# A change to a kernel

A Trainium2 kernel in raw Bass. Each change is traced through the code before it is run; then its result is given, and at the end why.

## The inputs

From the reference program:

~~~python
D_MODEL = 1024
BATCH = 1
SEQ = 512
DEPTH = 2
EPS = 1e-6
ROPE_THETA = 10000.0
NEG = -1e30
TINY = 1e-30
Q_BLOCK = 128
NSA_HEADS = 8
NSA_KV_GROUPS = 2
NSA_HEAD_DIM = 64
CMP_BLOCK = 32
CMP_STRIDE = 16
CMP_HIDDEN = 4 * NSA_HEAD_DIM
SLC_BLOCK = 64
SLC_TOPK = 16
N_LOCAL_FORCED = 2
FORCE_BONUS = 1e4
SLC_Q_BLOCK = 64
WINDOW = 512
MLA_HEADS = 8
MLA_Q_LORA = 256
MLA_KV_LORA = 128
MLA_NOPE = 64
MLA_ROPE = 32
MLA_V = 64
D_FF = 4 * D_MODEL
NSA_Q_COLS = NSA_HEADS * NSA_HEAD_DIM
NSA_KV_COLS = 2 * NSA_KV_GROUPS * NSA_HEAD_DIM
NSA_GATE_COLS = 3 * NSA_HEADS
IN_SPLITS = (NSA_Q_COLS, NSA_KV_COLS, NSA_KV_COLS, NSA_KV_COLS, NSA_GATE_COLS,
             MLA_Q_LORA, MLA_KV_LORA, MLA_ROPE, D_MODEL, D_MODEL)
IN_COLS = sum(IN_SPLITS)
kernel_name = 'hybrid_nsa_mla_gated_block'
_gather_bg = jax.vmap(jax.vmap(lambda t, i: t[i]))
_drawn_inputs = setup_inputs
def setup_inputs(seed: int = 0) -> dict:
    key = jax.random.key(seed)
    ks = jax.random.split(key, 20)
    L = DEPTH
    hd = NSA_HEAD_DIM
    def nrm(k, shape, scale):
        return jax.random.normal(k, shape, jnp.float32) * scale
    def gain(k, shape):
        return 1.0 + nrm(k, shape, 0.02)
    return {
        'x': nrm(ks[0], (BATCH, SEQ, D_MODEL), 1.0),
        'attn_norm': gain(ks[1], (L, D_MODEL)),
        'w_in': nrm(ks[2], (L, D_MODEL, IN_COLS), D_MODEL ** -0.5),
        'cmp_pe': nrm(ks[3], (L, 2, CMP_BLOCK, hd), 0.1),
        'cmp_w1': nrm(ks[4], (L, 2, CMP_BLOCK * hd, CMP_HIDDEN), (CMP_BLOCK * hd) ** -0.5),
        'cmp_w2': nrm(ks[5], (L, 2, CMP_HIDDEN, hd), CMP_HIDDEN ** -0.5),
        'nsa_w_o': nrm(ks[6], (L, NSA_Q_COLS, D_MODEL), NSA_Q_COLS ** -0.5),
        'mla_q_norm': gain(ks[7], (L, MLA_Q_LORA)),
        'mla_kv_norm': gain(ks[8], (L, MLA_KV_LORA)),
        'mla_w_uq': nrm(ks[9], (L, MLA_Q_LORA, MLA_HEADS * (MLA_NOPE + MLA_ROPE)), MLA_Q_LORA ** -0.5),
        'mla_w_ukv': nrm(ks[10], (L, MLA_KV_LORA, MLA_HEADS * (MLA_NOPE + MLA_V)), MLA_KV_LORA ** -0.5),
        'mla_w_o': nrm(ks[11], (L, MLA_HEADS * MLA_V, D_MODEL), (MLA_HEADS * MLA_V) ** -0.5),
        'w_out': nrm(ks[12], (L, D_MODEL, D_MODEL), D_MODEL ** -0.5),
        'mlp_norm': gain(ks[13], (L, D_MODEL)),
        'w_up': nrm(ks[14], (L, D_MODEL, D_FF), D_MODEL ** -0.5),
        'w_down': nrm(ks[15], (L, D_FF, D_MODEL), D_FF ** -0.5),
        'final_norm': gain(ks[16], (D_MODEL,)),
    }
def setup_inputs(seed=0):
    import zlib
    import numpy as np
    out = dict(_drawn_inputs(seed))
    spreads = {}
    factors = {'attn_norm': 8.0,
     'cmp_pe': 2.711,
     'mla_q_norm': 8.0,
     'mla_kv_norm': 8.0,
     'final_norm': 2.846}
    for name, (base, spread) in spreads.items():
        noise = np.random.default_rng([zlib.crc32(name.encode()), seed]).standard_normal(out[name].shape)
        drawn = base * np.exp(spread * noise) if base else spread * noise
        out[name] = jnp.asarray(drawn.astype(out[name].dtype))
    for name, factor in factors.items():
        out[name] = (out[name] * factor).astype(out[name].dtype)
    return out
~~~

## The kernel

This version passes the check below. Parts that the changes do not touch are left out, as marked.

~~~python
from contextlib import ExitStack
import concourse.bass as bass
from concourse import mybir
F32 = mybir.dt.float32
R32 = mybir.dt.float32r
BF16 = mybir.dt.bfloat16
ACT = mybir.ActivationFunctionType
ALU = mybir.AluOpType
AX = mybir.AxisListType
P = 128
L = 2
S = 512
# ... lines 13 to 136 left out
class Chain:
    def __init__(self, eng, sem):
        self.eng, self.sem, self.n = eng, sem, 0
    def restart(self):
        self.eng.sem_clear(self.sem)
        self.n = 0
    def mark(self, ins):
        ins.then_inc(self.sem, 1)
        self.n += 1
    def wait(self):
        self.eng.wait_ge(self.sem, self.n)
def build(nc, units, units_n, params, x_in, tables, cf32, cmasks, gates_dram, out):
    ctx = ExitStack()
    with ctx:
# ... lines 151 to 154 left out
        def sem(name):
            return ctx.enter_context(nc.semaphore(name))
# ... lines 157 to 169 left out
        on = sb("on", [P, 2, 3, S], R32)
        vblk = sb("vblk", [P, 2, 4, P], R32)
        F = sb("F", [P, 8, S], F32)
# ... lines 173 to 178 left out
        constb = sb("constb", [P, 3, P], BF16)
# ... lines 180 to 204 left out
        identb, causal = constb[:, 0, :], constb[:, 1, :]
        cmask = constb[:, 2, :].rearrange("p (q n) -> p q n", q=QT)
# ... lines 207 to 213 left out
        def sems(*names):
            return [sem(n) for n in names]
        eps = small[:, 0, 16:17]
        tbf = E[:, 3:5, :].rearrange("p a n -> p (a n)")
        half_out = [E[:, 4, :], E[:, 5, :], Y[:, 0, :], Y[:, 1, :], rs[:, :], kpe[:, :], E[:, 0, :], E[:, 1, :]]
        final = [F[:, 4, :], F[:, 5, :], F[:, 6, :], F[:, 7, :], F[:, 0, :], F[:, 1, :], Y[:, 0, :], Y[:, 1, :]]
        def wslot(u):
            return narrow[:, SN[u] % 2] if u in SN else wsplit[:, BN[u] % 2]
        def staged(u):
            return stage_n[:, SN[u] % 2, :] if u in SN else stage[:, BN[u] % 2, :]
        def split_begins(eng, l, u, f=0):
            if u in SN:
                eng.wait_ge(s_wn[SN[u] % 2], l * (8 * NS) + (SN[u] // 2 + 1) * 16)
            else:
                eng.wait_ge(s_w[BN[u] % 2], l * (8 * NB) + f * (16 * KT) + (BN[u] // 2 + 1) * 16)
            eng.wait_ge(s_wused, l * NU + f * U_QUARTER + (earlier(u) + 1 + WUSED0))
        def split_rounded(eng, l, u, f=0):
            if u in SN:
                eng.wait_ge(s_whin, l * NS + (SN[u] + 1))
            else:
                eng.wait_ge(s_whi, l * NB + f * U_QUARTER + (BN[u] + 1))
        def split_done(eng, l, u, f=0):
            if u in SN:
                eng.wait_ge(s_wlon[SN[u] % 2], l * (NS // 2) + (SN[u] // 2 + 1))
            else:
                eng.wait_ge(s_wlo[BN[u] % 2], l * (NB // 2) + f * KT + (BN[u] // 2 + 1))
        def g_tile(t):
            return PS[BANK[t]]
        def last_tile(n):
            return PS[LAST_BANKS[n % 4]]
        def b_tile(m):
            return (SB + TP)[m % 4]
        def pt_view(slot, c, qt):
            if qt < 3:
                t = PT[:, slot, c, 0:QT * PT_STEP].rearrange("p (k n) -> p k n", n=PT_STEP)
                return t[:, 0:qt + 1, qt * P:(qt + 1) * P]
            t = PT[:, slot, c, P:P + QT * PT_STEP].rearrange("p (k n) -> p k n", n=PT_STEP)
            return t[:, 0:QT, 2 * P:3 * P]
        def tp_view(i, qt):
            return TP[i][:, 0:(qt + 1) * P].rearrange("p (k n) -> p k n", n=P)
        def closes(j):
            t, e, br, qt = JOBS[j]
            if qt > 0 or (j < NSA_NJ and br == 0):
                return None
            return (0 if j < NSA_NJ else HEADS) + 2 * t + e
        def o_place(n, c):
            tile, half = n // 2, slice(64 * (n % 2), 64 * (n % 2) + 64)
            return on[half, c, tile, :] if tile < 3 else xg[half, c, tile, :]
        def prob(j, w):
            return F[:, PROB_ROWS[j % len(PROB_ROWS)], 0:w]
        s_const, s_init = sems("s_const", "s_init")
        s_params = sem("s_params")
        s_x = sems("s_x0", "s_x1", "s_x2", "s_x3")
        s_w = sems("s_w0", "s_w1")
        s_wn = sems("s_wn0", "s_wn1")
        s_whi, s_whin = sems("s_whi", "s_whin")
        s_wlon = sems("s_wlon0", "s_wlon1")
        s_wlo = sems("s_wlo0", "s_wlo1")
        s_wused = sem("s_wused")
        s_first = sem("s_first")
# ... lines 274 to 280 stand in the diff
        s_cosd, s_rot, s_roped = sems("s_cosd", "s_rot", "s_roped")
        s_rhi, s_rlo, s_kl = sems("s_rhi", "s_rlo", "s_kl")
        s_vhi, s_vlo = sems("s_vhi", "s_vlo")
        s_cc, s_tb, s_tbhi, s_tblo = sems("s_cc", "s_tb", "s_tbhi", "s_tblo")
        s_tgT, s_tg, s_gt = sems("s_tgT", "s_tg", "s_gt")
        s_pe1, s_swap, s_kpe = sems("s_pe1", "s_swap", "s_kpe")
        s_csq, s_cms, s_crms, s_cdiag, s_cspread = sems("s_csq", "s_cms", "s_crms", "s_cdiag", "s_cspread")
        s_cf, s_chi, s_clo = sems("s_cf", "s_chi", "s_clo")
        s_ty = sem("s_ty")
        s_gst = sems("s_gst0", "s_gst1")
        s_ald = sems("s_ald0", "s_ald1")
        s_gld = sems("s_gld0", "s_gld1", "s_gld2", "s_gld3")
        s_hcp, s_hsum, s_ht, s_hs = sems("s_hcp", "s_hsum", "s_ht", "s_hs")
        s_hT, s_hThi = sems("s_hT", "s_hThi")
        s_kchi = sem("s_kchi")
        s_cs, s_cmax, s_cexp, s_cw = sems("s_cs", "s_cmax", "s_cexp", "s_cw")
        s_cT, s_cThi = sems("s_cT", "s_cThi")
        s_scores, s_max, s_exp, s_rsum, s_scl = sems("s_scores", "s_max", "s_exp", "s_rsum", "s_scl")
        s_trans, s_phi, s_plo = sems("s_trans", "s_phi", "s_plo")
        s_pv = sem("s_pv")
        s_ohi, s_ofree, s_olo = sems("s_ohi", "s_ofree", "s_olo")
        s_mready, s_mhi, s_mlo = sems("s_mready", "s_mhi", "s_mlo")
        s_mab, s_mg, s_mghi, s_mglo = sems("s_mab", "s_mg", "s_mghi", "s_mglo")
        s_hsq, s_hhi, s_hlo = sems("s_hsq", "s_hhi", "s_hlo")
        s_fin, s_out = sems("s_fin", "s_out")
        s_stand = sem("s_stand")
        s_carry = sem("s_carry")
        s_dvec = sem("s_dvec")
        block = ctx.enter_context(nc.Block())
        @block.sync
        def _(sp):
            def load(n, eng_slot):
                sp.dma_start(stage[:, eng_slot, :], units[bass.ds(n, 1)].rearrange("o p n -> (o p) n")).then_inc(s_w[eng_slot], 16)
            def load_narrow(n, slot):
                sp.dma_start(stage_n[:, slot, :], units_n[bass.ds(n, 1)].rearrange("o p n -> (o p) n")).then_inc(s_wn[slot], 16)
            for slot in range(2):
                if slot == 1:
                    sp.wait_ge(s_x[2], 16)
                sp.dma_start(stage[:, slot, :], units[slot]).then_inc(s_w[slot], 16)
            sp.wait_ge(s_x[3], 16)
            for slot in range(2):
                sp.dma_start(stage_n[:, slot, :], units_n[slot]).then_inc(s_wn[slot], 16)
            with sp.Fori(0, L) as l:
                for u in range(U_MLP):
                    if u == U_OUT:
                        sp.wait_ge(s_wused, l * NU + (U_OUT + WUSED0))
                        for slot in range(2):
                            load_narrow(l * NS + (NS + slot), slot)
                    if u in BN:
                        split_done(sp, l, u)
                        load(l * NB + (BN[u] + 2), BN[u] % 2)
                    elif SN[u] < NS - 2:
                        split_done(sp, l, u)
                        load_narrow(l * NS + (SN[u] + 2), SN[u] % 2)
                with sp.Fori(0, QUARTERS * KT) as i:
                    for y in range(2):
                        b = BN[U_MLP] + y
                        sp.wait_ge(s_wlo[b % 2], l * (NB // 2) + i + (b // 2 + 1))
                        load(l * NB + i * 2 + (b + 2), b % 2)
# ... lines 340 to 347 left out
        def _(pool):
            pool.dma_start(par_all[:, :], params).then_inc(s_params, 16)
            pool.memset(ones[:, :], 1.0).then_inc(s_init, 1)
            pool.memset(vblk[:, :, :, :].bitcast(F32), 0.0).then_inc(s_init, 1)
            pool.wait_ge(s_x[1], 16)
            pool.dma_start(constf[:, :, :], cf32).then_inc(s_const, 16)
            pool.dma_start(F[:, 4, 0:3 * P].rearrange("p (c n) -> p c n", c=3), cmasks).then_inc(s_const, 16)
            pool.dma_start(rope[:, :, :], tables).then_inc(s_const, 16)
            pool.wait_ge(s_const, 48)
            with pool.Fori(0, L) as l:
                def key_rest(br):
                    pool.wait_ge(s_rhi, l * 6 + (br + 1))
                    for gr in range(2):
                        src = F[64 * gr:64 * gr + 64, 4 + (br + 1) % 2, :]
# ... lines 362 to 380 left out
                def output_rest(n, scaled):
# ... lines 382 to 384 left out
                    pool.tensor_tensor(o_place(n, 1), F[half_, 5, :], F[half_, 4, :], ALU.add)\
# ... lines 386 to 436 left out
                def load_late_gate(m):
# ... lines 438 to 442 left out
                    pool.dma_start(F[:, m % 4, :], gates_dram[KT + m]).then_inc(s_gld[m % 4], 16)
                for m in range(4):
                    load_late_gate(m)
                for m in range(KT):
# ... lines 447 to 451 left out
                    pool.tensor_tensor(H[:, 1, m, :], F[:, 6 + m % 2, :], H[:, 0, m, :], ALU.subtract).then_inc(s_mglo, 1)
                with pool.Fori(0, QUARTERS) as f:
                    for m in range(KT):
# ... lines 455 to 457 left out
                        pool.tensor_tensor(F[:, m % 2, :], Y[:, m % 2, :], Y[:, m % 2, :], ALU.mult)\
                            .then_inc(s_hsq, 1)
        @block.scalar
        def _(act):
# ... lines 462 to 464 left out
            def square(n, m, x_ready, gain):
# ... lines 466 to 468 left out
                act.activation(F[:, m % 2 if m > 0 else 2, :], x[:, m, :], ACT.Square).then_inc(s_sq, 1)
# ... lines 470 to 478 left out
            act.wait_ge(s_eps, 1)
# ... lines 480 to 486 left out
            with act.Fori(0, L) as l:
                def emptied(t):
                    act.wait_ge(s_gfree, l * NG + (TILE[t] + 1 + GFREE0))
                def swap(r):
# ... lines 491 to 493 left out
                    for q in range(4):
                        o = q ^ 1
                        ins = act.activation(F[32 * q:32 * q + 32, r % 2, :], g_tile(ROPED[r])[32 * o:32 * o + 32, :], ACT.Copy)
                    ins.then_inc(s_rot, 1)
                def q_hi(t):
                    act.wait_ge(s_roped, l * 7 + (t + 4))
                    q = F[:, 4 + (t + 3) % 2, :]
                    act.activation(QS[0:64, 2 * t, :], q[0:64], ACT.Copy, scale=NSA_SCALE)
                    act.activation(QS[64:128, 2 * t + 1, :], q[64:128], ACT.Copy, scale=NSA_SCALE).then_inc(s_rhi, 1)
                def k_hi(br):
                    act.wait_ge(s_roped, l * 7 + (2 + br))
                    for gr in range(2):
                        k = F[64 * gr:64 * gr + 64, 4 + (br + 1) % 2, :]
# ... lines 507 to 517 left out
                def copies(kind):
                    if kind == 0:
                        act.wait_ge(s_roped, l * 7 + 1)
                        src = F[:, 4, :]
# ... lines 522 to 537 left out
                def swap_key():
                    act.wait_ge(s_pe1, l + 1)
                    act.activation(F[64:96, 6, :], kpe[96:128, :], ACT.Copy)
                    act.activation(F[96:128, 6, :], kpe[64:96, :], ACT.Copy).then_inc(s_swap, 1)
# ... lines 542 to 553 left out
                def hidden_copy(kind):
                    act.wait_ge(s_wused, l * NU + (UNIT["W1", 4 * kind + 3] + 1 + WUSED0))
                    act.activation(F[0:64, 6, 256 * kind:256 * kind + 256], O[kind][64:128, 0:256], ACT.Copy)\
                        .then_inc(s_hcp, 1)
                def hidden_tanh(kind):
                    cols = slice(256 * kind, 256 * kind + 256)
                    act.wait_ge(s_hsum, l * 2 + (kind + 1))
                    act.activation(F[0:64, 6, cols], F[0:64, 7, cols], ACT.Tanh, scale=0.5).then_inc(s_ht, 1)
# ... lines 562 to 570 left out
                        act.activation(dst, src, ACT.Copy, scale=0.5).then_inc(s_hThi, 1)
                def kc_hi():
                    act.wait_ge(s_wused, l * NU + (UNIT["W2K", 0] + 1 + WUSED0))
                    act.activation(kcmp[:, 0, :], g_tile(("W2K", 0))[:, 0:64], ACT.Copy).then_inc(s_kchi, 1)
                def vc_hi():
                    act.wait_ge(s_wused, l * NU + (UNIT["W2V", 0] + 1 + WUSED0))
                    for b in range(4):
                        rows = slice(32 * b, 32 * b + 32)
                        src = g_tile(("W2V", 0))[rows, 0:2 * HD].rearrange("p (g n) -> p g n", g=2)
                        ins = act.activation(vblk[rows, :, b, 0:HD], src, ACT.Copy)
                    ins.then_inc(s_kchi, 1)
                def compressed_exp(i):
                    act.wait_ge(s_kpe, l + 1)
                    act.wait_ge(s_cmax, l * 2 + (i + 1))
                    act.activation(E[:, 3 + i, :], F[:, 4 + i, :], ACT.Exp).then_inc(s_cexp, 1)
                def compressed_hi(gr):
                    act.wait_ge(s_cT, l * 2 + (gr + 1))
                    act.activation(pcT[:, gr, 0, :], g_tile(("WT", gr))[:, :], ACT.Copy).then_inc(s_cThi, 1)
                def probs_hi(j):
                    hp, qt = j // QT, JOBS[j][3]
                    act.wait_ge(s_trans, l * NJ + (j + 1))
                    if hp >= 2:
                        act.wait_ge(s_pv, l * NHP + (hp - 1))
                    act.activation(pt_view(hp % 2, 0, qt), tp_view(j % 2, qt), ACT.Copy).then_inc(s_phi, 1)
                def exps(i):
                    w = (JOBS[i][3] + 1) * P
                    act.wait_ge(s_max, l * NJ + (i + 1))
                    act.activation(prob(i, w), SB[i % 2][:, 0:w], ACT.Exp, bias=nmx[:, i % 4:i % 4 + 1],
                                   accum_out=sums[:, i % 4:i % 4 + 1]).then_inc(s_exp, 1)
                def output_hi(j, n):
                    half_ = slice(64 * (n % 2), 64 * (n % 2) + 64)
                    act.wait_ge(s_pv, l * NHP + (j // QT + 1))
                    if n >= 2:
                        act.wait_ge(s_olo, l * NHEAD + (n - 1))
                    if n == 6:
                        act.wait_ge(s_wused, l * NU + (UNIT["GATE", NGATE - 1] + 1 + WUSED0))
                    act.activation(F[half_, 4, :], O[n % 2][64:128, :], ACT.Copy)
                    act.activation(o_place(n, 0), O[n % 2][0:64, :], ACT.Copy).then_inc(s_ohi, 1)
                def gate_tanh(i):
                    emptied(("GATE", i))
                    act.activation(Y[:, i % 2, :], Y[:, i % 2, :], ACT.Tanh, scale=0.5).then_inc(s_ty, 1)
                def mla_begin(p):
                    act.wait_ge(s_scores, l * NJ + QK_AFTER[p])
                    if p < 2:
                        for e in range(2):
                            ins = act.activation(MK[64:128, p, e, 0, :], kpe[64:128, :], ACT.Copy)
                        ins.then_inc(s_mhi, 1)
                def mla_q(p, e):
                    emptied(("MQ", p, e))
                    act.activation(MQ[:, p % 2, e, 0, :], E[:, e, :], ACT.Copy).then_inc(s_mhi, 1)
                def mla_k(p):
                    act.wait_ge(s_mready, l * 12 + (3 * p + 3))
                    for e in range(2):
                        ins = act.activation(MK[0:64, p % 2, e, 0, :], g_tile(("MK", p, 0))[64 * e:64 * e + 64, :], ACT.Copy)
                    ins.then_inc(s_mhi, 1)
                def mla_v(p):
                    act.wait_ge(s_pv, l * NHP + V_AFTER[p])
                    act.wait_ge(s_wused, l * NU + (UNIT["MLA", p] + 1 + WUSED0))
                    src = g_tile(("MV", p, 0))[:, :].rearrange("p (a n) -> p a n", n=HD)
# ... lines 630 to 636 stand in the diff
                    if u in BN and item != ("GATE", FIRST_GATE - 1):
                        split_hi(l, BIG[BN[u] + 2])
                    if u == 0:
                        spread(l * 2)
                    if name == "VC":
                        copies(0)
                    if name == "KS":
                        blocks_hi(0)
                    if item == ("V", 0):
                        k_hi(0)
                        copies(1)
                    if name == "KW":
                        blocks_hi(1)
                    if item == ("V", 1):
                        v_hi()
                        k_hi(1)
                    if item == ("CQ", 0):
                        q_hi(0)
                    if item == ("CQ", 1):
                        q_hi(1)
                    if name == "CQ":
                        c_square(i)
                    if item == ("Q", 2):
                        c_root()
                    if name == "MISC":
                        q_hi(2)
                        swap_key()
                    if item == ("Q", 3):
                        nsa_gates()
                        hidden_copy(0)
                        hidden_tanh(0)
                    if item in ROPED:
                        swap(ROPED.index(item))
                    if item == ("GATE", 0):
                        hidden_hi(0)
                        split_hi(l, UNIT["W2K", 0])
                        q_hi(3)
                    if item == ("GATE", 2):
                        kc_hi()
                    if item == ("W1", 7):
                        hidden_copy(1)
                        hidden_tanh(1)
                    if name == "GATE":
                        gate_tanh(i)
                    for n in SMALL_AT.get(item, []):
                        split_hi(l, SMALL[n])
                act.wait_ge(s_cspread, l * 2 + 2)
                for i in range(STEPS):
                    if 0 <= i - LAG_SPLIT < NJ:
                        probs_hi(i - LAG_SPLIT)
                    if i < NJ:
                        exps(i)
                    if i == 0:
                        hidden_hi(1)
                    if i in (2, 4):
                        compressed_exp(i // 4)
                    if i == 3:
                        vc_hi()
# ... lines 695 to 715 left out
                    if 10 <= i < 13:
                        c_hi(i - 10)
                for m in range(KT):
                    if m % 2 == 1:
                        split_hi(l, U_WB + m // 2 + 2)
                    act.wait_ge(s_mg, l * KT + (m + 1))
                    act.activation(H[:, 0, m, :], F[:, 6 + m % 2, :], ACT.Copy).then_inc(s_mghi, 1)
                for m in range(KT):
                    split_hi(l, U_OUT + m + 2)
                    square(l * 2 + 1, m, l * NG + (G_OUT + m + 1 + GFREE0), par[:, PR_MLP + m:PR_MLP + m + 1])
                def up(f):
                    for m in range(KT):
                        if isinstance(f, int) and m == 0:
                            root(l * 2 + 1)
                        split_hi(l, U_MLP + m + 2, f)
                        if isinstance(f, int) and m == 0:
                            spread(l * 2 + 1)
                        act.wait_ge(s_gfree, l * NG + f * U_QUARTER + (G_MLP + m + 1 + GFREE0))
                        act.activation(H[:, 0, m, :], Y[:, m % 2, :], ACT.Square).then_inc(s_hhi, 1)
                up(0)
                with act.Fori(0, QUARTERS - 1) as f:
                    for m in range(KT):
                        split_hi(l, U_MLP + KT + m + 2, f)
                    up(f + 1)
                for m in range(KT):
                    if m < KT - 1:
                        split_hi(l, NU - KT + m + 2)
                    square(l * 2 + 2, m, (l + 1) * NG + (GFREE0 - KT + m + 1), nextgain[:, m:m + 1])
                split_hi(l, NU + 1)
            root(L * 2)
        @block.vector
        def _(dve):
            chain = Chain(dve, s_dvec)
            def split_lo(l, u, f=0):
                split_rounded(dve, l, u, f)
                dve.tensor_tensor(wslot(u)[:, 1, :], staged(u), wslot(u)[:, 0, :], ALU.subtract)\
                    .then_inc(s_wlon[SN[u] % 2] if u in SN else s_wlo[BN[u] % 2], 1)
            def rest(out_ap, full, scale, hi):
                return dve.scalar_tensor_tensor(out_ap, full, scale, hi, ALU.mult, ALU.subtract)
            def norm_sum(n, m, gain):
                dve.wait_ge(s_sq, n * KT + (m + 1))
                if m > 0:
                    if m > 1:
                        dve.wait_ge(s_sqadd, n * KT + m)
                    dve.tensor_tensor(F[:, 2, :], F[:, 2, :], F[:, m % 2, :], ALU.add).then_inc(s_sqadd, 2 if m == 1 else 1)
                dve.wait_ge(s_xhi, n * KT + (m + 1))
                rest(xg[:, 1, m, :], x[:, m, :], gain, xg[:, 0, m, :]).then_inc(s_xlo, 1)
            def norm_diagonals(n):
                dve.wait_ge(s_rms, n + 1)
                dve.reciprocal(rc[:, 0, :], rc[:, 1, :]).then_inc(s_rec, 1)
                dve.wait_ge(s_const, 48)
                dve.wait_ge(s_rec, n + 1)
                dve.tensor_tensor(F[:, 3, :].rearrange("p (q n) -> p q n", q=QT), ident.unsqueeze(1).broadcast_to([P, QT, P]),
                                  rc[:, 0, :].unsqueeze(2).broadcast_to([P, QT, P]), ALU.mult).then_inc(s_diag, 1)
            dve.sem_inc(s_gfree, GFREE0)
            dve.memset(eps, EPS).then_inc(s_eps, 1)
            dve.wait_ge(s_params, 16)
            split_lo(0, 0)
            for m in range(KT):
# ... lines 775 to 781 stand in the diff
                    dve.tensor_tensor(dst, g_tile(tile)[:, :], rs[:, :], ALU.mult).then_inc(s_gfree, 1)
                def own(item):
                    dve.wait_ge(s_gfree, l * NG + (TILE[item] + 1 + GFREE0))
                def q_lo(t):
                    dve.wait_ge(s_rhi, l * 6 + (t + 3))
                    q = F[:, 4 + (t + 3) % 2, :]
                    rest(QS[64:128, 2 * t, :], q[0:64], NSA_SCALE, QS[0:64, 2 * t, :])
                    rest(QS[0:64, 2 * t + 1, :], q[64:128], NSA_SCALE, QS[64:128, 2 * t + 1, :]).then_inc(s_rlo, 1)
                def cosines(r):
                    dve.wait_ge(s_wused, l * NU + (UNIT[ROPED[r]] + 1 + WUSED0))
                    dve.wait_ge(s_tab, l + 1)
                    if r >= 2:
                        dve.wait_ge(s_roped, l * 7 + (r - 1))
                    dve.tensor_tensor(F[:, 2 + r % 2, :], g_tile(ROPED[r])[:, :], cosR, ALU.mult).then_inc(s_cosd, 1)
                def rotated(r):
                    dve.wait_ge(s_rot, l * 7 + (r + 1))
                    dve.tensor_tensor(F[:, r % 2, :], F[:, r % 2, :], sinR, ALU.mult).then_inc(s_gfree, 1)
                    if r == 2:
                        dve.wait_ge(s_cc, l * 2 + 1)
                    if r in (3, 4):
                        dve.wait_ge(s_kl, l * 2 + (r - 2))
                    if r in (5, 6):
                        dve.wait_ge(s_rlo, l * 4 + (r - 4))
                    own(ROPED[r])
                    dve.tensor_tensor(F[:, 4 + r % 2, :], F[:, 2 + r % 2, :], F[:, r % 2, :], ALU.add).then_inc(s_roped, 1)
                def v_lo():
                    dve.wait_ge(s_vhi, l + 1)
                    for tt in range(QT):
                        src = SB[tt // 2][:, 256 * (tt % 2):256 * (tt % 2) + 256].rearrange("p (a n) -> p a n", n=HD)
                        both = VN[:, tt, :, :, :].rearrange("p b g n -> p (b g) n")
                        ins = rest(both[:, :, HD:P], src, rc[:, 0, tt:tt + 1], both[:, :, 0:HD])
                    ins.then_inc(s_vlo, 1)
                def blocks(kind):
                    dve.wait_ge(s_cc, l * 2 + (kind + 1))
                    if kind == 1:
                        dve.wait_ge(s_tblo, l * 2 + 1)
                    tb = tbf.rearrange("p (j g n) -> p j g n", j=16, g=2)
                    dve.memset(tb[:, :, :, N_CMP:NC], 0.0)
                    tok = E[:, 1:3, :].rearrange("p g (n r) -> p r g n", r=16)[:, 0:16:2]
                    for hf in range(2):
                        pe = par[:, PR_PE + 16 * kind + 8 * hf:PR_PE + 16 * kind + 8 * hf + 8]
                        pe = pe.unsqueeze(2).unsqueeze(3).broadcast_to([P, 8, 2, N_CMP])
                        ins = dve.tensor_tensor(tb[:, 8 * hf:8 * hf + 8, :, 0:N_CMP], tok[:, :, :, hf:hf + N_CMP], pe,
                                                ALU.add)
                    ins.then_inc(s_tb, 1)
                def blocks_lo(kind):
                    dve.wait_ge(s_tbhi, l * 2 + (kind + 1))
                    dve.tensor_tensor(TB[:, kind, :, 1, :], tbf.rearrange("p (j n) -> p j n", j=16), TB[:, kind, :, 0, :],
                                      ALU.subtract)\
                        .then_inc(s_tblo, 1)
                def key_products():
                    own(("MISC", 0))
                    dve.tensor_tensor(kpe[64:128, :], E[64:128, 5, :], tabM[64:128, :], ALU.mult).then_inc(s_pe1, 1)
                def key_sum():
                    dve.wait_ge(s_swap, l + 1)
                    dve.tensor_tensor(kpe[64:128, :], kpe[64:128, :], F[64:128, 6, :], ALU.add).then_inc(s_kpe, 1)
                def nsa_gates():
                    dve.wait_ge(s_tg, l + 1)
                    dve.tensor_scalar(gt[:, :, :], gt[:, :, :], 0.5, 0.5, ALU.mult, ALU.add).then_inc(s_gfree, 1)
# ... lines 841 to 861 left out
                def hidden_sum(kind):
                    cols = slice(256 * kind, 256 * kind + 256)
                    dve.wait_ge(s_hcp, l * 2 + (kind + 1))
                    dve.tensor_tensor(F[0:64, 7, cols], O[kind][0:64, 0:256], F[0:64, 6, cols], ALU.add).then_inc(s_hsum, 1)
                def hidden(kind):
                    cols = slice(256 * kind, 256 * kind + 256)
                    dve.wait_ge(s_ht, l * 2 + (kind + 1))
                    dve.scalar_tensor_tensor(F[0:64, 7, cols], F[0:64, 6, cols], 1.0, F[0:64, 7, cols], ALU.add, ALU.mult)\
# ... lines 870 to 893 left out
                def compressed_max(i):
# ... lines 895 to 899 left out
                    ins = dve.tensor_tensor(F[:, 4 + i, :].rearrange("p (a n) -> p a n", n=NC), sc,
# ... lines 901 to 944 left out
                def output_lo(n):
                    half_ = slice(64 * (n % 2), 64 * (n % 2) + 64)
                    dve.wait_ge(s_ohi, l * NHEAD + (n + 1))
                    dve.tensor_tensor(F[half_, 5, :], O[n % 2][0:64, :], o_place(n, 0), ALU.subtract)\
# ... lines 949 to 1089 left out
                for m in range(KT):
# ... lines 1091 to 1095 left out
                    dve.scalar_tensor_tensor(F[:, 4 + m % 2, :], F[:, m % 4, :], 1.0, b_tile(m)[:, :], ALU.add, ALU.mult)\
# ... lines 1097 to 1103 left out
                    dve.tensor_tensor(F[:, 6 + m % 2, :], F[:, 4 + m % 2, :], half_out[m], ALU.add).then_inc(s_mg, 1)
# ... lines 1105 to 1110 left out
                def up(f):
                    for m in range(KT):
# ... lines 1113 to 1123 left out
                        dve.tensor_tensor(H[:, 1, m, :], F[:, m % 2, :], H[:, 0, m, :], ALU.subtract).then_inc(s_hlo, 1)
# ... lines 1125 to 1144 left out
        def _(pe):
# ... lines 1146 to 1159 left out
            def mean_square(n):
                pe.wait_ge(s_sqadd, n * KT + KT)
                for tt in range(QT):
                    ins = pe.matmul(SB[1][:, tt:tt + 1], F[:, 2, tt * P:(tt + 1) * P], ones[:, 0:1], start=True, stop=True)
                ins.then_inc(s_ms, 1)
            def spread(n):
                pe.wait_ge(s_diag, n + 1)
                pe.matmul(SB[0][:, :], ones[:, :], F[:, 3, :], start=True, stop=True).then_inc(s_spread, 1)
            pe.sem_inc(s_wused, WUSED0)
            with pe.Fori(0, L) as l:
# ... lines 1170 to 1181 left out
                    unit(u)
                    for tt in range(QT):
                        dst = SB[tt // 2][:, 256 * (tt % 2):256 * (tt % 2) + 256]
                        for k in range(4):
                            a, b = rows(xg, 4 * hf + k), wtile(u, k, 256)
                            cols = slice(tt * P, (tt + 1) * P)
                            pe.matmul(dst, a(0)[:, cols], b(0), start=hf == 0 and k == 0 and tt % 2 == 0, stop=False,
                                      skip_group_check=True)
                            pe.matmul(dst, a(0)[:, cols], b(1), start=False, stop=False, skip_group_check=True)
                            ins = pe.matmul(dst, a(1)[:, cols], b(0), start=False, stop=hf == 1 and k == 3,
                                            skip_group_check=True)
                    ins.then_inc(s_wused, 1)
                def gates_T():
                    free(("GT", 0))
                    pe.wait_ge(s_pe1, l + 1)
                    pe.sem_inc(s_carry, 1)
                    for tt in range(QT):
                        ins = pe.transpose(g_tile(("GT", 0))[:, 24 * tt:24 * tt + 24], E[0:24, 5, tt * P:(tt + 1) * P],
                                           ident[0:24, 0:24])
                    ins.then_inc(s_tgT, 1)
                def hidden(i):
                    kind, u = i // 4, UNIT["W1", i]
                    if i % 4 == 0:
                        pe.wait_ge(s_tblo, l * 2 + (kind + 1))
                    unit(u)
                    for c in range(4):
                        j = 4 * (i % 4) + c
                        for b in range(2):
                            ins = pe.matmul(O[kind][:, 0:256], TB[:, kind, j, :, :].rearrange("p c n -> p (c n)"), wtile(u, c, 256)(b),
                                            start=j == 0 and b == 0, stop=j == 15 and b == 1)
                    ins.then_inc(s_wused, 1)
                def hidden_T(kind):
                    free(("HT", kind))
                    pe.wait_ge(s_hs, l * 2 + (kind + 1))
                    pe.sem_inc(s_carry, 1)
                    for c in range(2):
                        ins = pe.transpose(g_tile(("HT", kind))[:, 64 * c:64 * c + 64],
                                           F[0:64, 7, 256 * kind + P * c:256 * kind + P * c + P], ident[0:64, 0:64])
                    ins.then_inc(s_hT, 1)
                def compressed_keys():
                    unit(UNIT["W2K", 0])
                    free(("W2K", 0))
                    emptied(("HT", 0))
                    for c in range(2):
                        ins = three(g_tile(("W2K", 0))[:, 0:64], wtile(UNIT["W2K", 0], c), lambda b: HK[:, b, c, :],
                                    c == 0, c == 1)
                    ins.then_inc(s_wused, 1)
                def compressed_values():
                    unit(UNIT["W2V", 0])
                    free(("W2V", 0))
                    emptied(("HT", 1))
                    for gr in range(2):
                        for c in range(2):
                            ins = three(g_tile(("W2V", 0))[:, 64 * gr:64 * gr + 64], lambda b: HV[:, b, c, gr, :],
                                        wtile(UNIT["W2V", 0], c, 64), c == 0, c == 1)
                    ins.then_inc(s_wused, 1)
                def compressed_scores(i, piece):
                    dst, q2 = g_tile(("CS", i)), piece // 4
                    qt = 2 * i + q2
# ... lines 1241 to 1246 stand in the diff
                            pe.matmul(dst[:, q2 * 256 + h * NC:q2 * 256 + (h + 1) * NC],
                                      QS[:, h, qt * P:(qt + 1) * P], kcmp[:, c, (h // 4) * NC:(h // 4 + 1) * NC],
                                      start=(piece == 0 and h == 0 and c == 0), stop=False, skip_group_check=True)
                    if piece % 4 == 3:
                        ins = pe.matmul(dst[:, q2 * 256:(q2 + 1) * 256], identb,
                                        cmask[:, qt, :].unsqueeze(1).broadcast_to([P, HEADS, NC]),
                                        start=False, stop=(q2 == 1), skip_group_check=True)
                    if piece == 7:
                        ins.then_inc(s_cs, 1)
                def weights_T(gr):
                    free(("WT", gr))
                    pe.wait_ge(s_cw, l * 2 + 2)
                    for qt in range(QT):
                        cols = (qt % 2) * 256 + gr * P
                        ins = pe.transpose(g_tile(("WT", gr))[:, qt * P:(qt + 1) * P], E[:, 3 + qt // 2, cols:cols + P],
                                           ident)
                    ins.then_inc(s_cT, 1)
                def c_mean_squares():
                    free(("CM", 0))
                    pe.wait_ge(s_csq, l * 3 + 3)
                    for kind, tiles in enumerate(((0, 1), (2,))):
                        for tt in range(QT):
                            for c in tiles:
                                ins = pe.matmul(g_tile(("CM", 0))[:, QT * kind + tt:QT * kind + tt + 1],
                                                csq[:, c, tt * P:(tt + 1) * P], ones[:, 0:1], start=c == tiles[0],
                                                stop=c == tiles[-1])
                    ins.then_inc(s_cms, 1)
                def c_spread(kind):
                    free(("CB", kind))
                    pe.wait_ge(s_cdiag, l + 1)
                    pe.matmul(g_tile(("CB", kind))[:, :], ones[:, :], csq[:, kind, :], start=True, stop=True)\
                        .then_inc(s_cspread, 1)
                def gate(i, piece):
                    u, dst = UNIT["GATE", i], g_tile(("GATE", i))[:, :]
                    if piece == 0:
                        unit(u)
                        free(("GATE", i))
                    for k in (2 * piece, 2 * piece + 1):
                        ins = three(dst, wtile(u, k), rows(xg, k), k == 0, k == KT - 1)
                    if piece == PIECES - 1:
                        ins.then_inc(s_wused, 1)
                def mla(p, piece):
                    u = UNIT["MLA", p]
                    if piece == 0:
                        pe.wait_ge(s_clo, l * 3 + 3)
                        unit(u)
                    free(tile_of(("MLA", p), piece))
                    dst = g_tile(tile_of(("MLA", p), piece))
                    if piece < 2:
                        for k in range(2):
                            ins = three(dst[:, :], wtile(u, 2 * k + piece), rows(cn, k), k == 0, k == 1)
                        ins.then_inc(s_mready, 1)
                    elif piece == 2:
                        three(dst[:, :], wtile(u, 4), rows(cn, 2), True, True).then_inc(s_mready, 1)
                    else:
                        for tt in range(QT):
                            ins = three(dst[:, tt * P:(tt + 1) * P], lambda c: cn[:, c, 2, tt * P:(tt + 1) * P],
                                        wtile(u, 5), True, True)
                        ins.then_inc(s_wused, 1)
                def gate_ahead(i):
                    project(("GATE", i), (lambda k: compressed_scores(i - 3, k)) if i in (3, 4) else None)
                for item in PREFIX:
                    name, i = item
                    if name == "V":
                        pe.wait_ge(s_rs, l * 2 + 1)
                        values_of(i)
                    elif name == "W1":
                        hidden(i)
                    elif name == "W2K":
                        compressed_keys()
                    elif name == "W2V":
                        continue
                    elif name == "GATE":
# ... lines 1320 to 1326 stand in the diff
                        project(item, lambda k: spread(l * 2) if k == 5 else None)
                    else:
                        project(item)
                    if item == ("Q", 2):
                        c_mean_squares()
                    if item == ("MISC", 0):
                        c_spread(0)
                        c_spread(1)
                    if item == ("W1", 3):
                        gates_T()
                    if item == ("GATE", 0):
                        hidden_T(0)
                def scores(i):
                    t, e, br, qt = JOBS[i]
                    w = (qt + 1) * P
                    dst = SB[i % 2]
                    if i >= 2:
                        pe.wait_ge(s_exp, l * NJ + (i - 1))
                    if i < NSA_NJ:
                        for c in range(2):
                            pe.matmul(dst[:, 0:w], QS[:, 2 * t + e, qt * P:w], KN[:, br, t // 2, c, 0:w],
                                      start=(c == 0), stop=False)
                    else:
                        if qt == QT - 1:
                            pe.wait_ge(s_mlo, l * NMLO + (MLO["MQ", t, e] + 1))
                            emptied(("MK", t, 0))
                        three(dst[:, 0:w], lambda c: MQ[:, t % 2, e, c, qt * P:w], lambda c: MK[:, t % 2, e, c, 0:w],
                              True, False)
                    pe.matmul(dst[:, qt * P:w], identb, causal, start=False, stop=True).then_inc(s_scores, 1)
                def turn(j):
                    pe.wait_ge(s_scl, l * NJ + (j + 1))
                    if j >= 2:
                        pe.wait_ge(s_plo, l * NJ + (j - 1))
                    else:
                        pe.wait_ge(s_gfree, l * NG + (LAST_T[j] + 1 + GFREE0))
                    for kt in range(JOBS[j][3] + 1):
                        ins = pe.transpose(TP[j % 2][:, kt * P:(kt + 1) * P], prob(j, S)[:, kt * P:(kt + 1) * P], ident)
                    ins.then_inc(s_trans, 1)
                def values(j):
                    t, e, br, kt = JOBS[j]
                    nsa, slot = j < NSA_NJ, (j // QT) % 2
                    n = (0 if nsa else HEADS) + 2 * t + e
                    dst = O[n % 2]
                    opens = kt == QT - 1 and br == 0
                    pe.wait_ge(s_plo, l * NJ + (j + 1))
                    if opens and n == 1:
                        emptied(("WT", 1))
                    if opens and n >= 2:
                        pe.wait_ge(s_ofree, l * NHEAD + (n - 1))
                    if opens and not nsa and e == 0:
                        emptied(("MV", t, 0))
                    if nsa and br == 1 and kt == 0:
                        gr, b = t // 2, 2 * (t % 2) + e
                        emptied(("WT", gr))
                        for c in range(2):
                            pe.matmul(dst[:, :], vblk[:, gr, b, :], pcT[:, gr, c, :], start=False, stop=False,
                                      skip_group_check=True)
                    v = VN[:, kt, br, t // 2, :] if nsa else MV[t % 2][:, kt, e, :]
                    for c in range(2):
# ... lines 1386 to 1588 left out
~~~

## The check

Each version is built for the chip and then run in the instruction-level simulator with its race detector on. The run must end, and the outputs must be finite and agree with the reference within bounds. A version can fail by a data race, a semaphore race, a deadlock, NaN or inf, wrong values, a read of memory that it has not written, or a refusal by the build. The simulator fills memory that was never written with NaN and refuses most reads of bytes that still belong to an earlier tile. The race detector takes semaphore waits and drains, with what follows from them, as order. Queue order serves between TensorE's matmuls and transposes, except in the row-tile case below; on another engine it does not order a compute instruction's write after an earlier compute instruction's read, whatever the distance. It also counts as data races, when nothing orders them, two engines on one PSUM bank and 32-partition quadrant, reads included; two matmuls from different row tiles of one tiling mode into one bank and quadrant; and two Pool instructions in which different Q7 cores both read or both write the same 16 partitions, the cores being counted from each operand's start partition. A wait on an engine's compute instruction covers its earlier compute instructions. Most reads of SBUF or PSUM bytes last written under another tensor's name are refused, padding included.

## Change 1, to the kernel above

~~~diff
--- before.py
+++ after.py
@@ -274,7 +274,7 @@
         s_gfree = sem("s_gfree")
         s_par = sem("s_par")
         s_sq, s_sqadd = sems("s_sq", "s_sqadd")
-        s_eps = sem("s_eps")
+        s_eps, s_masks = sems("s_eps", "s_masks")
         s_ms, s_rms, s_rec, s_diag, s_spread, s_rs = sems("s_ms", "s_rms", "s_rec", "s_diag", "s_spread", "s_rs")
         s_tab = sem("s_tab")
         s_xhi, s_xlo = sems("s_xhi", "s_xlo")
@@ -630,7 +630,7 @@
                     act.activation(MV[p % 2][:, :, :, 0:HD].rearrange("p t e n -> p (t e) n"), src, ACT.Copy)\
                         .then_inc(s_mhi, 1)
                 act.wait_ge(s_par, l + 1)
-                act.wait_ge(s_init, 3)
+                act.wait_ge(s_init, 2)
                 root(l * 2)
                 for u, item in enumerate(PREFIX):
                     name, i = item
@@ -775,7 +775,7 @@
                 norm_sum(0, m, par_all[:, PR_ATTN + m:PR_ATTN + m + 1])
             split_lo(0, 1)
             dve.wait_ge(s_const, 48)
-            dve.tensor_copy(constb[:, :, :].rearrange("p c n -> p (c n)"), F[:, 4, 0:3 * P]).then_inc(s_init, 1)
+            dve.tensor_copy(constb[:, :, :].rearrange("p c n -> p (c n)"), F[:, 4, 0:3 * P]).then_inc(s_masks, 1)
             with dve.Fori(0, L) as l:
                 def evac(tile, unit, dst):
                     dve.wait_ge(s_wused, l * NU + (UNIT[unit] + 1 + WUSED0))
@@ -1241,6 +1241,7 @@
                     if piece == 0:
                         free(("CS", i))
                         emptied(("W2K", 0))
+                        pe.wait_ge(s_masks, 1)
                         pe.wait_ge(s_rlo, l * 4 + 4)
                     for h in (2 * (piece % 4), 2 * (piece % 4) + 1):
                         for c in range(2):
@@ -1320,7 +1321,7 @@
                         gate_ahead(i)
                     elif name == "KC":
                         project(item, lambda k: pe.wait_ge(s_xlo, l * 16 + (k + 1)))
-                        pe.wait_ge(s_init, 3)
+                        pe.wait_ge(s_init, 2)
                         pe.wait_ge(s_const, 48)
                         mean_square(l * 2)
                     elif name == "VC":
~~~

### Trace

1. The hunks, in order.
   - Semaphores: `s_masks` is created beside `s_eps`.
   - ACT, top of each layer: `act.wait_ge(s_init, 3)` becomes 2.
   - DVE prologue: the copy `F[:, 4, 0:3 * P]` -> `constb` now increments `s_masks`, not `s_init`.
   - PE, `compressed_scores` with `piece == 0`: adds `pe.wait_ge(s_masks, 1)`.
   - PE, after the KC projection: `s_init` wait goes from 3 to 2.

2. Count of `s_init`. The printed increments are Pool's `memset(ones)` (value 1) and `memset(vblk)` (value 2), and formerly the DVE copy (3). The final value is now 2. Both changed waits ask for 2, so both can end, and only the two Pool increments together meet them. No DVE increment can stand in for a memset. Any wait for 3 in the omitted lines would hang; none is printed.

3. What do the waits at 2 protect? PE's `mean_square` reads `ones[:, 0:1]`, and ACT's `vc_hi` writes `vblk[rows, :, b, 0:HD]` over the memset. Both memsets are covered at value 2. `ident` lies in the fp32 constants, covered by `pe.wait_ge(s_const, 48)`, which stays.

4. Count of `s_masks`. It has one increment before the loop, is never cleared in the printed lines, and is waited for at 1. Layer 0 waits for the real copy; layer 1 finds 1 already. `constb` is written once, so the layer-independent value is right. The DVE copy waits only for Pool's `s_const` 48 and for earlier DVE work, none of which needs the compressed scores, so no cycle arises there.

5. Can PE read `constb` before the wait? The printed readers are `identb` and `cmask` in `compressed_scores` (`piece % 4 == 3`), and `identb`, `causal` in `scores`. The transposes `gates_T`, `hidden_T`, `weights_T` and `turn` use `ident`, not `identb`. `gate_ahead(i)` calls `compressed_scores(i - 3, k)` for i = 3 and 4. In the first, k = 0 issues the wait and k = 3 is the first read of `constb`. `project` itself is left out, but piece 0 also holds the `start=True` matmul and `free`, so it must come first.

6. Can `scores(0)` run before that wait? Its only printed guards are `s_exp` from i = 2 on and the MLA ones, so it leans on PE's earlier waits. The PREFIX loop calls `gate_ahead` in its `GATE` branch, while the stepped gates use `gate(i, piece)`. ACT's prefix runs `kc_hi()` at `("GATE", 2)`, just ahead of gates 3 and 4, and the steps begin with `compressed_exp` at i = 2 and 4. The PREFIX table is omitted; the printed structure puts the compressed scores before the steps. PE's wait then blocks its later instructions too.

7. Lost order: the DVE copy reads `F[:, 4, 0:384]`, and `rotated(0)` later writes `F[:, 4 + r % 2, :]`, the same row. Formerly ACT's wait for 3 led through `s_rot` to this write. Queue order on DVE does not order a write after an earlier read. Does something else? In `rotated(0)` the multiply increments `s_gfree`, and then `own(ROPED[0])` waits for that count before the add. That is a wait on a DVE instruction later than the copy, and it covers earlier ones. `norm_diagonals(0)` likewise waits `s_rec >= 1` on its own reciprocal. The write is ordered.

8. Does another engine write row 4 sooner? ACT's `copies(0)`, `k_hi` and `q_hi` read it after `s_roped`. ACT's `output_hi` writes it after `s_pv`, far beyond PE's `s_masks` wait. Pool's `key_rest` reads it after `s_rhi`. Omitted Pool bodies cannot be judged.

9. Other DVE prologue work formerly covered by value 3: `norm_sum` reads rows 0, 1, 2 and writes the low halves of `xg`; `split_lo(0, 1)` reads the stage.
   - PE's KC projection waits `s_xlo` to 8.
   - `mean_square` waits `s_sqadd` at 8 (2 + 6 x 1), covering the last read of rows 0 and 1. ACT's later row writes follow through `s_ms`, `root` and PE's `s_wused`.
   - SP refills a stage slot after `split_done`, a wait on `s_wlo`, so the stage read is covered.

10. Resources: one more semaphore. The printed list has somewhat over a hundred, and the Trainium skill's overview gives 256 per NeuronCore. No tensor, bank or operand changes.

11. Weighing: no fault follows from the printed lines. The riskiest access is the first write of `F[:, 4, :]` by `rotated(0)`, which lost its route through ACT's wait for 3; `own(ROPED[r])` and the `s_rec` wait close it. The remaining doubt is an omitted reader of `constb` or an omitted wait on `s_init` at 3. The forecast is a pass.

Verdict before the run: it passes the check (chance of passing: 89 in 100).

### Result

The version passed the check. It also gave the right result on a Trainium2 chip.

## Why change 1 passed

A near version failed with a semaphore race:

~~~text
SemaphoreRace: PE (I-5828) waits for semaphore $101 s_init >= 2, which can be met by Pool (I-669) (incremented it to 1), Pool (I-670) (incremented it to 2) and also by Pool (I-669) (incremented it to 1), DVE (I-3670) (incremented it to 3): on hardware the wait may pass after either.
~~~

From that version to this one:

~~~diff
--- before.py
+++ after.py
@@ -275,5 +275,5 @@
         s_par = sem("s_par")
         s_sq, s_sqadd = sems("s_sq", "s_sqadd")
-        s_eps = sem("s_eps")
+        s_eps, s_masks = sems("s_eps", "s_masks")
         s_ms, s_rms, s_rec, s_diag, s_spread, s_rs = sems("s_ms", "s_rms", "s_rec", "s_diag", "s_spread", "s_rs")
         s_tab = sem("s_tab")
@@ -776,5 +776,5 @@
             split_lo(0, 1)
             dve.wait_ge(s_const, 48)
-            dve.tensor_copy(constb[:, :, :].rearrange("p c n -> p (c n)"), F[:, 4, 0:3 * P]).then_inc(s_init, 1)
+            dve.tensor_copy(constb[:, :, :].rearrange("p c n -> p (c n)"), F[:, 4, 0:3 * P]).then_inc(s_masks, 1)
             with dve.Fori(0, L) as l:
                 def evac(tile, unit, dst):
@@ -1242,4 +1242,5 @@
                         free(("CS", i))
                         emptied(("W2K", 0))
+                        pe.wait_ge(s_masks, 1)
                         pe.wait_ge(s_rlo, l * 4 + 4)
                     for h in (2 * (piece % 4), 2 * (piece % 4) + 1):
~~~

Moving the DVE copy off `s_init` raises three questions: which increments satisfy the waits for 2, what orders the copy before the readers of `constb`, and what orders it before the overwrite of `F[:, 4, :]`. In the near version the copy still did `.then_inc(s_init, 1)` while PE waited for 2. The message names the pairings: Pool I-669 and I-670, or Pool I-669 and DVE I-3670. The second pairing would let PE pass before Pool's `vblk` memset has finished, so the count would not identify the producers. The deciding rule follows from the message: an increment that a wait does not count, and that could stand in for one that it counts, must be ordered after the wait or after the increments that it counts, and nothing printed orders the DVE copy's increment after either.

With `.then_inc(s_masks, 1)` only the two Pool memsets remain on `s_init`, so 2 means both. The earlier passing kernel waited for 3, the total of all three increments, which needs every one.

Waiting for 2 no longer covers the copy. `pe.wait_ge(s_masks, 1)` covers it at `piece == 0`, ahead of the first mask matmul at piece 3, as the wait on `s_rlo` beside it already does, since it counts later DVE compute instructions. For `causal` in `scores`, PE's in-order stream carries the same wait, provided the compressed scores come first; the pass agrees. `F[:, 4, :]` stays safe because `own(ROPED[r])` makes DVE wait for its own later multiply before `rotated(0)` overwrites the row. Removing only the `s_masks` wait is not run.

The trace in hindsight. The forecast was right. Step 2 decided it: two `s_init` increments remain and "No DVE increment can stand in for a memset", the fault in the near version's message. Steps 4 to 6 follow the new wait to the readers of `constb`, and step 7 closes the overwrite of row 4. Recounted: `s_sqadd` reaches 2 + 6 = 8, and the printed semaphores come to 109 with `s_masks`. Step 6 rested on the omitted PREFIX table, step 5 on the omitted `project`, and steps 2 and 8 left unseen waits and Pool bodies open. The passing run settles those doubts for the check, and the separate chip run gave the right result.

To carry over. When a wait's threshold on a semaphore shared by two engines is lowered, check that each increment which the new value does not count is ordered after the wait or after the increments that it counts, and, where no other wait or drain orders the producer no longer counted before its first reader, give it its own semaphore and a wait before that reader.
